# Transformer layer with rotary attention, convolution branch and convolutional gated feed-forward

A Trainium2 kernel in Tile, and a series of changes to it. Each change is traced through the code, then its result is given.

The kernel first normalises, modulates and projects the tokens, with `ada_later` computing modulation rows in the background, then runs attention units beside a convolution branch and an output projection. Most products are split into high and low `F32R` parts and summed by three matmuls. The feed-forward layers run in sets: `run_set` forms seven products in four PSUM banks, `evac` combines them into output blocks, `wprep` builds the next set's left operands, and `feeder` refills the right operands. Generators such as `post` and `down_ops` are advanced a step at a time between products. The scheduler derives the waits from tile accesses, and a tile takes a slot of its tag at its first write once the earlier holder is released.

## The inputs

The reference program's inputs, by name, type and shape:

~~~text
x: float32 [1, 2048, 1024]
c: float32 [1, 1024]
w_ada: float32 [1, 1024, 6144]
b_ada: float32 [1, 6144]
w_in: float32 [1, 1024, 1792]
q_norm_g: float32 [1, 64]
k_norm_g: float32 [1, 64]
conv_dw_w: float32 [1, 31, 512]
conv_dw_b: float32 [1, 512]
conv_ln_g: float32 [1, 512]
conv_ln_b: float32 [1, 512]
w_conv_pw2: float32 [1, 512, 512]
attn_out_g: float32 [1, 8, 64]
conv_out_g: float32 [1, 8, 64]
w_o: float32 [1, 1024, 1024]
ln1_g: float32 [1, 1024]
ln1_b: float32 [1, 1024]
w_up: float32 [1, 1024, 5632]
ffn_dw_w: float32 [1, 3, 5632]
ffn_dw_b: float32 [1, 5632]
w_down: float32 [1, 2816, 1024]
ln2_g: float32 [1, 1024]
ln2_b: float32 [1, 1024]
~~~

## The kernel

This version passes the check below. Parts that the changes do not touch are left out, as marked.

~~~python
from contextlib import ExitStack, nullcontext
import numpy as np
import concourse.bass as bass
import concourse.tile as tile
from concourse import mybir
from concourse._compat import with_exitstack
from concourse.masks import make_identity
F32 = mybir.dt.float32
F32R = mybir.dt.float32r
AF = mybir.ActivationFunctionType
ALU = mybir.AluOpType
AX = mybir.AxisListType.X
PSUM = bass.MemoryType.PSUM
DRAM = bass.MemoryType.DRAM
P = 128
D = 1024
S = 2048
NT = 16
KD = D // P
NH = 8
HD = 64
DFF = 2816
NJ = DFF // P
CW = 31
EPS = 1e-6
ALPHA = 2.0 ** 0.25
@with_exitstack
def layer_kernel(ctx, tc, x, cT, w_ada, b_ada, b_adaT, w_in, qg2, kg2, rope, conv_t, cmask, mmask,
                 conv_b, conv_ln_g, conv_ln_b, w_pw2, attn_g, conv_g, w_o, ln1, w_up,
                 dw_w, dw_b, w_down, ln2, out, upto=99, dbg=None):
    nc = tc.nc
    V, A, G, T, SY = nc.vector, nc.scalar, nc.gpsimd, nc.tensor, nc.sync
    dbg = dbg or {}
    x_v = x.rearrange("(h b r s) d -> h r s b d", h=2, b=64, r=8)
    out_v = out.rearrange("(h b r s) d -> h r s b d", h=2, b=64, r=8)
    def pool(es, name, side="left", space=None):
        kw = dict(space=space) if space is not None else dict(side=side)
        return es.enter_context(tc.tile_pool(name=name, bufs=1, reuse_waits="tile", **kw))
    const = pool(ctx, "const")
    dram = ctx.enter_context(tc.tile_pool(name="dram", bufs=1, space=DRAM))
    q_d = dram.tile([NT, P, 512], F32, name="q_d")
    h_d = dram.tile([NT, P, 512], F32, name="h_d")
    mix_d = dram.tile([KD, P, S], F32, name="mix_d")
    mod_d = dram.tile([4, D], F32, name="mod_d")
    x1_d = dram.tile([NT, P, D], F32, name="x1_d")
    u_d = dram.tile([2, 2, 2, P, 4, 512], F32, name="u_d")
    t_d = dram.tile([2, 4, P, 4, 512], F32, name="t_d")
    g_d = dram.tile([NJ, P, S], F32, name="g_d")
    w_d = dram.tile([7, P, NJ // 2, 512], F32, name="w_d")
    ident = const.tile([P, P], F32, name="ident")
    make_identity(nc, ident)
    ones = const.tile([P, P], F32, name="ones")
    V.memset(ones, 1.0)
    blk = const.tile([P, 2], F32, name="blk")
# ... lines 55 to 57 left out
    mhalf = const.tile([P, 32], F32, name="mhalf")
    V.memset(mhalf, -0.5)
    agc = const.tile([P, 4], F32, name="agc")
    cgc = const.tile([P, 4], F32, name="cgc")
    clg = const.tile([P, 4], F32, name="clg")
    clb = const.tile([P, 4], F32, name="clb")
    gf = const.tile([P, 2 * NJ], F32, name="gf")
    psx = ExitStack()
    psp = pool(psx, "psp", space=PSUM)
    def bank():
        return psp.tile([P, 512], F32, name="b", bufs=8)
    def load_rows(t, s):
        for i in range(2):
            SY.dma_start(t[i * 64:(i + 1) * 64], x_v[s // 8, s % 8, i])
    def rstd_of(pl, var, n, tag, eps=EPS):
        t = pl.tile([P, n], F32, name=tag + "_e", bufs=3)
        V.tensor_scalar(t, var, eps, None, op0=ALU.add)
        r = pl.tile([P, n], F32, name=tag + "_r", bufs=3)
        G.tensor_tensor(r, t, mhalf[:, 0:n], op=ALU.pow)
        return r
    def ln_stats(pl, src, tag):
        n = src.shape[-1] // 512
        st = pl.tile([P, n, 6], F32, name=tag + "_st", bufs=3)
        for i in range(n):
            V.bn_stats(st[:, i, :], src[:, i * 512:(i + 1) * 512])
        mv = pl.tile([P, 2], F32, name=tag + "_mv", bufs=3)
        V.bn_aggr(mv, st)
        return mv[:, 0:1], rstd_of(pl, mv[:, 1:2], 1, tag)
    def affine(dst, src, mu, r, g, b):
        V.scalar_tensor_tensor(dst, src, mu, g, op0=ALU.subtract, op1=ALU.mult)
        V.scalar_tensor_tensor(dst, dst, r, b, op0=ALU.mult, op1=ALU.add)
    def affine3(pl, dst, src, mu, r, g, b, tag, end=None):
        nm = pl.tile([P, 1], F32, name=tag + "_n", bufs=3)
        G.tensor_scalar(nm, mu, r, -1.0, op0=ALU.mult, op1=ALU.mult)
        A.activation(dst, src, AF.Identity, scale=r, bias=nm)
        G.tensor_tensor(dst, dst, g, op=ALU.mult)
        (end or V).tensor_tensor(dst, dst, b, op=ALU.add)
    def mm3(ps, wh, wl, mh, ml, first, last):
        T.matmul(ps, lhsT=wh, rhs=mh, start=first, stop=False)
        T.matmul(ps, lhsT=wh, rhs=ml, start=False, stop=False)
        T.matmul(ps, lhsT=wl, rhs=mh, start=False, stop=last)
    def split(hi, lo, src, eh=None, el=None):
        if eh is None:
            A.activation(hi, src, AF.Copy)
        else:
            eh.tensor_scalar(hi, src, 1.0, 0.0, op0=ALU.mult, op1=ALU.add)
        (el or V).tensor_tensor(lo, src, hi.bitcast(F32), op=ALU.subtract)
    def transpose4(src, w=P):
        ps = bank()
        for i in range(4):
            T.transpose(ps[:, i * P:(i + 1) * P], src(i), ident)
        return ps
    kv = ExitStack()
    kvp = pool(kv, "kvp")
    K1 = kvp.tile([P, 2, S], F32R, name="K1")
    vt = kvp.tile([P, NT, P], F32, name="vt")
    units = [(p, c) for c in range(4) for p in range(4)]
    prep0, prep1 = [], []
    mmk = kvp.tile([P, 2, 4], F32, name="mmk")
    def drain(gen, n=None):
        while n is None or n > 0:
            if next(gen, "end") == "end":
                return
            n = None if n is None else n - 1
    def unit_prep(pl, p, c, res, qpl=None):
        g = p // 2
        qd = []
        for h in range(2):
            t = (qpl or pl).tile([P, 4, 2, 64], F32, name="qd", bufs=4 if qpl else 3)
# ... lines 127 to 132 left out
        mm = pl.tile([P, 8, 4], F32, name="mm", bufs=2)
        mz = pl.tile([P, 72], F32, name="mz", bufs=2)
        V.memset(mz, 0.0)
        for h in range(2):
            ps = transpose4(lambda i: qd[h][:, i].rearrange("p a d -> p (a d)"))
            q1 = pl.tile([P, 512], F32R, name="q1%d" % h, bufs=2)
            q2 = pl.tile([P, 512], F32R, name="q2%d" % h, bufs=2)
# ... lines 140 to 164 left out
    with ExitStack() as ph:
# ... lines 166 to 172 left out
        def alloc_w(pl, *names):
            for n in names:
                wih[n] = pl.tile([P, KD, chunks[n][1]], F32R, name="wh_" + n)
                wil[n] = pl.tile([P, KD, chunks[n][1]], F32R, name="wl_" + n)
        alloc_w(wi, "kv", "q")
        qgt = wks.tile([P, 2, 64], F32, name="qgt")
        kgt = wks.tile([P, 2, 64], F32, name="kgt")
        cs = wks.tile([P, KD], F32, name="cs")
# ... lines 181 to 184 left out
        def t4k(shape=(P, D), stage=False):
            if stage:
                return st.tile(list(shape), F32, name="stage", bufs=3)
            return wks.tile(list(shape), F32, name="x", bufs=3)
        c_sb = wks.tile([P, KD], F32, name="c_sb")
        SY.dma_start(c_sb, cT)
        A.activation(cs, c_sb, AF.Silu)
        def load_x(s):
            xt = t4k()
            load_rows(xt, s)
            return xt
        def load_w(n, stage=False, ks=range(KD), engines=(V,), wait=False):
            c0, w = chunks[n]
            kk = D // w
            jobs = []
            for i, k in enumerate(ks[::kk]):
                raw = t4k((P, kk, w), stage)
                SY.dma_start(raw, w_in[k * P:(k + kk) * P, c0:c0 + w].rearrange("(k p) c -> p k c", p=P))
                jobs.append((wih[n][:, k:k + kk, :], wil[n][:, k:k + kk, :], raw, None, engines[i % len(engines)]))
                if not wait:
                    split(*jobs.pop())
            return jobs
        bT = wks.tile([P, 2 * KD], F32, name="bT")
        SY.dma_start(bT, b_adaT)
        def ada_first(hf):
            raw = [wi2.tile([P, KD, 512], F32, name="ada", tag="w%s_%s" % (i, "ga"[hf])) for i in "lh"]
# ... lines 211 to 218 left out
            for v in (1, 0):
                acc = wk.tile([P, 512], F32, name="acc", tag="qr", bufs=3)
                for k in range(KD):
# ... lines 222 to 225 left out
                    else:
                        for i in range(4):
                            T.matmul(pm[:, v * 4 + i:v * 4 + i + 1], lhsT=raw[v][:, k, i * P:(i + 1) * P],
                                     rhs=cs[:, k:k + 1], start=False, stop=False, skip_group_check=True)
                        yield
                for i in range(4):
                    T.matmul(pm[:, v * 4 + i:v * 4 + i + 1], lhsT=acc[:, i * P:(i + 1) * P],
                             rhs=ones[:, 0:1], start=False, stop=True, skip_group_check=True)
            mc[hf] = wks.tile([P, 2, 4], F32, name="mc%d" % hf)
            for v in range(2):
                V.tensor_scalar(mc[hf][:, v], pm[:, v * 4:v * 4 + 4], float(v), None, op0=ALU.add)
        def ada_later():
            for i, v in enumerate((2, 3, 4, 5)):
                for h in range(2):
                    c0 = v * D + h * 512
                    acc = wka.tile([P, 512], F32, name="acc", bufs=1)
                    for k in range(KD):
                        raw = wka.tile([P, 512], F32, name="ar", bufs=3)
                        SY.dma_start(raw, w_ada[k * P:(k + 1) * P, c0:c0 + 512])
                        if k == 0:
                            V.tensor_scalar(acc, raw, cs[:, 0:1], None, op0=ALU.mult)
                        else:
                            V.scalar_tensor_tensor(acc, raw, cs[:, k:k + 1], acc, op0=ALU.mult, op1=ALU.add)
                        yield
                    br = wka.tile([P, 512], F32, name="ar", bufs=3)
                    SY.dma_start(br[0:1, :], b_ada[0:1, c0:c0 + 512])
                    ps = bank()
                    T.matmul(ps, lhsT=ones, rhs=acc, start=True, stop=False)
                    T.matmul(ps, lhsT=ones[0:1, :], rhs=br[0:1], start=False, stop=True)
                    A.activation(acc[0:1], ps[0:1], AF.Identity, bias=1.0 if v == 4 else 0.0,
                                 scale=1 / ALPHA if v == 5 else 1.0)
                    SY.dma_start(mod_d[i:i + 1, h * 512:(h + 1) * 512], acc[0:1, :])
                    yield
        def normed(xt):
            mu, r = ln_stats(wks, xt, "ln0")
            nm = wks.tile([P, 1], F32, name="ln0_n", bufs=3)
            G.tensor_scalar(nm, mu, r, -1.0, op0=ALU.mult, op1=ALU.mult)
            A.activation(xt, xt, AF.Identity, scale=r, bias=nm)
            return xt
        def transposed(xt, hf):
            ps = transpose4(lambda i: xt[:, (hf * 4 + i) * P:(hf * 4 + i + 1) * P])
            return [ps[:, i * P:(i + 1) * P] for i in range(4)]
        def modulated(uh, ul, hf, src, on_pool=False):
            u = wks.tile([P, 4, P], F32, name="u", bufs=1)
            for i in range(4):
                sc, sh = mc[hf][:, 1, i:i + 1], mc[hf][:, 0, i:i + 1]
                if i % 2 or not on_pool:
                    A.activation(u[:, i], src[i], AF.Identity, scale=sc, bias=sh)
                else:
                    G.tensor_scalar(u[:, i], src[i], sc, sh, op0=ALU.mult, op1=ALU.add)
            split(uh[:, hf * 4:hf * 4 + 4], ul[:, hf * 4:hf * 4 + 4], u)
        def u_tiles():
            return [wks.tile([P, KD, P], F32R, name=n, bufs=3) for n in ("uh", "ul")]
        def prep(s):
            xt = normed(load_x(s))
            u = u_tiles()
            for hf in range(2):
                modulated(*u, hf, transposed(xt, hf))
            return u
        def proj(u, n, ps=None, ks=range(KD)):
            w = chunks[n][1]
            ps = bank() if ps is None else ps
            for k in ks:
                mm3(ps[:, 0:w], u[0][:, k, :], u[1][:, k, :], wih[n][:, k, :], wil[n][:, k, :],
                    k == 0, k == KD - 1)
            return ps
        def rms_rope(ps, n, gt, tag):
            pv = ps.rearrange("p (h d) -> p h d", d=64)
            nb = 1
            sq = wk.tile([P, n, 64], F32, name=tag + "a", bufs=nb)
            A.activation(sq, pv, AF.Square)
            ss = wk.tile([P, n], F32, name=tag + "ss", bufs=2)
            V.tensor_reduce(ss, sq, axis=AX, op=ALU.add)
            V.tensor_scalar(ss, ss, 1.0 / 64, EPS, op0=ALU.mult, op1=ALU.add)
            r = wk.tile([P, n], F32, name=tag + "rst", bufs=2)
            G.tensor_tensor(r, ss, mhalf[:, 0:n], op=ALU.pow)
            qn = wk.tile([P, n, 64], F32, name=tag + "n", bufs=nb)
            V.tensor_tensor(qn, pv, r.unsqueeze(2).broadcast_to([P, n, 64]), op=ALU.mult)
            t1 = wk.tile([P, n, 64], F32, name=tag + "b", tag=tag + "a", bufs=nb)
            G.tensor_tensor(t1, qn, gt[:, 0:1, :].broadcast_to([P, n, 64]), op=ALU.mult)
            t2 = wk.tile([P, n, 64], F32, name=tag + "r", bufs=3 if tag == "q" else 1)
# ... lines 307 to 313 left out
        def keys(s, u, ps=None):
            rt = wk.tile([P, 2, 64], F32, name="rt", bufs=2)
            SY.dma_start(rt, rope[:, s, :, :])
            gq = wk.tile([P, 2, 64], F32, name="gq", bufs=4)
            gk = wk.tile([P, 2, 64], F32, name="gk", bufs=2)
# ... lines 319 to 322 left out
            kd = wk.tile([P, 2, 2, 64], F32, name="kd", bufs=2)
# ... lines 324 to 326 left out
        def keys_end(s, kd):
            kp = bank()[:, 0:2 * P].rearrange("p (g t) -> p g t", g=2)
            for g in range(2):
                T.transpose(kp[:, g, :], kd[:, g].rearrange("p a d -> p (a d)"), ident)
            dst = K1[:, :, s * P:(s + 1) * P]
            A.activation(dst, kp, AF.Copy)
            V.tensor_tensor(dst[64:128], kp[64:128], dst[64:128].bitcast(F32), op=ALU.subtract)
        def queries(s, u, gq, ps=None):
            ps = proj(u, "q") if ps is None else ps
            t1, qr = rms_rope(ps, 8, gq, "q")
            V.tensor_tensor(qr, t1, qr, op=ALU.add)
            SY.dma_start(q_d[s], qr.rearrange("p h d -> p (h d)"))
        def glu(s, u):
            pg = proj(u, "g")
            yield
            sg = wk.tile([P, 512], F32, name="sg", tag="qr", bufs=3)
            A.activation(sg, pg, AF.Sigmoid)
            pa = proj(u, "a")
            V.tensor_tensor(sg, pa, sg, op=ALU.mult)
            SY.dma_start(h_d[s], sg)
            yield
# ... lines 348 to 358 left out
        def flip(s):
            for hf in range(2):
                ps = transpose4(lambda i: xs[s][:, (hf * 4 + i) * P:(hf * 4 + i + 1) * P])
                A.activation(xs[s][:, hf * 512:(hf + 1) * 512], ps, AF.Copy)
        def half(s, hf):
            modulated(*us[s], hf, [xs[s][:, (hf * 4 + i) * P:(hf * 4 + i + 1) * P] for i in range(4)], True)
# ... lines 365 to 394 left out
        for gi, grp in enumerate(groups):
# ... lines 396 to 400 left out
            for s in grp:
                queries(s, us[s], ks[s][0], proj(us[s], "q", pss[s, "q"], hi) if gi == 0 else None)
                if len(grp) == 1 and nxt < NT:
                    us[nxt] = prep(nxt)
            if last:
                for s in grp:
                    keys_end(s, ks[s][1])
                for _ in bg:
                    pass
                wix.close()
# ... lines 411 to 415 left out
            for i, s in enumerate(grp):
                for _ in glu(s, us[s]):
                    if last:
                        drain(gen0, 4)
                if i == 0 and len(grp) > 1 and nxt < NT:
                    us[nxt] = prep(nxt)
                if not last:
                    keys_end(s, ks[s][1])
                if gi > 0:
                    for _ in range(7):
                        next(bg, None)
            if gi == len(groups) - 2:
                us[14] = prep(14)
                us[15] = prep(15)
        drain(gen0)
    if upto < 1:
        for n, t in (("q_d", q_d), ("h_d", h_d), ("mod_d", mod_d)):
            SY.dma_start(dbg[n], t)
        SY.dma_start(dbg["K1"], K1.bitcast(F32))
# ... lines 435 to 442 left out
    K2 = at.tile([P, 2, S], F32R, name="K2")
    def second_keys(g):
        for c in range(0, S, 512):
            k1 = K1[0:64, g, c:c + 512].bitcast(F32)
            if g == 0 and c % 1024 == 0:
                A.activation(K2[0:64, g, c:c + 512], k1, AF.Copy)
            else:
                G.tensor_scalar(K2[0:64, g, c:c + 512], k1, 1.0, 0.0, op0=ALU.mult, op1=ALU.add)
            V.tensor_copy(K2[64:72, g, c:c + 512].rearrange("p (i t) -> p i t", t=P),
                          ones[64:72].unsqueeze(1).broadcast_to([8, 4, P]))
    second_keys(0)
    def rescale(pl, o, gain, r):
        rb = pl.tile([P, 4, 2, 64], F32, name="rb", bufs=1)
        A.activation(rb, r.rearrange("p (i h) -> p i h", h=2).unsqueeze(3).broadcast_to([P, 4, 2, 64]), AF.Copy)
        ps = transpose4(lambda i: rb[:, i].rearrange("p h d -> p (h d)"))
        V.scalar_tensor_tensor(o, o, gain, ps, op0=ALU.mult, op1=ALU.mult)
    def unit_end(p, c, po, lp, ld):
        o = wk.tile([P, 512], F32, name="o", bufs=2)
        A.activation(o, po, AF.Copy)
        V.tensor_tensor(lp, lp, ld, op=ALU.add)
        osq = wk.tile([P, 512], F32, name="osq", bufs=1)
        A.activation(osq, o, AF.Square)
        ls = wk.tile([P, 8], F32, name="ls", bufs=2)
        yield
        yield
        pl = bank()
        for i in range(2):
            T.matmul(pl[i * 64:(i + 1) * 64, :], lhsT=ones[:, 0:64], rhs=lp[:, i, :], start=True, stop=True)
        l2 = wk.tile([P, 512], F32, name="l2", bufs=1)
        A.activation(l2, pl, AF.Square, scale=EPS ** 0.5)
        V.tensor_tensor(osq, osq, l2, op=ALU.add)
        yield
        yield
        st = bank()
        for i in range(4):
            T.matmul(st[:, i * 2:i * 2 + 2], lhsT=osq[:, i * P:(i + 1) * P], rhs=blk, start=True, stop=True)
        A.activation(ls, st[:, 0:8], AF.Copy)
        G.tensor_tensor(ls, ls, mhalf[:, 0:8], op=ALU.pow)
        for _ in range(5):
            yield
        rescale(wk, o, agc[:, p:p + 1], ls)
        SY.dma_start(mix_d[p, :, c * 512:(c + 1) * 512], o)
        yield
    GROUP = 3
    def flush():
        state["gate"] = pvs[-1].last
        with tc.high_priority(300):
            for f in pvs:
                f()
        del pvs[:]
    def unit_main(p, c, q, step, pvs):
# ... lines 494 to 496 left out
        lp = wk.tile([P, 2, 512], F32, name="lp", bufs=1)
        ld = wk.tile([P, 2, 512], F32, name="ld", bufs=1)
        first = {}
        for kt in range(NT):
            k1 = K1[:, g, kt * P:(kt + 1) * P]
            k2 = K2[0:72, g, kt * P:(kt + 1) * P]
            pr = wk.tile([P, 2, 512], F32, name="pr", bufs=6)
# ... lines 504 to 512 left out
            def pv(kt=kt, pr=pr):
                for i in range(2):
# ... lines 515 to 517 left out
                    if "gate" in state:
                        tc.add_manual_dep(state["pv"], state["gate"].name, mybir.DependencyInfo(
                            mybir.DependencyClass.Sync, mybir.DependencyReason.DATA), reason="pairs")
                        tc.add_manual_dep(state["pv"], state["s"].name, mybir.DependencyInfo(
                            mybir.DependencyClass.NoSync, mybir.DependencyReason.DATA), reason="pairs")
                        del state["gate"]
                if kt == NT - 1:
                    ends.append(unit_end(p, c, po, lp, ld))
            pv.last = ex
            pvs.append(pv)
            onv = kt % 4 == 3 if (p, c) != units[-1] else kt % 4 != 1
            eng, acc, key = (V, ld, "v") if onv else (G, lp, "g")
            if key not in first:
                first[key] = pr
            elif first[key] is not None:
                eng.tensor_tensor(acc, first[key], pr, op=ALU.add)
                first[key] = None
            else:
                eng.tensor_tensor(acc, acc, pr, op=ALU.add)
    woh = []
    wol = []
# ... lines 539 to 541 left out
    def load_wo():
        wr = pool(wrx, "wr", "right")
        wp = pool(wox, "wpC", "right")
        g1 = wp.tile([P, D], F32, name="row_g1")
        SY.dma_start(g1, mod_d[0:1].broadcast_to([P, D]))
        for k in range(KD):
            woh.append(wp.tile([P, D], F32R, name="woh%d" % k))
            wol.append(wp.tile([P, D], F32R, name="wol%d" % k))
            for h in range(2):
                sl = slice(h * 512, (h + 1) * 512)
                raw = wp.tile([P, 512], F32, name="rw", bufs=2)
                SY.dma_start(raw, w_o[k * P:(k + 1) * P, sl])
                V.tensor_tensor(raw, raw, g1[:, sl], op=ALU.mult)
                yield
                split(woh[k][:, sl], wol[k][:, sl], raw)
                yield
        def load_mix(t):
            raw = wp.tile([P, KD, P], F32, name="mr", bufs=1)
            SY.dma_start(raw, mix_d[:, :, t * P:(t + 1) * P].rearrange("k p t -> p k t"))
            mh = wp.tile([P, KD, P], F32R, name="mh", bufs=2)
            ml = wp.tile([P, KD, P], F32R, name="ml", bufs=2)
            split(mh, ml, raw, None, G)
            mixes[t] = mh, ml
        mixes["load"] = load_mix
        mixes["raw"] = [wr.tile([P, KD, P], F32, name="wr%d" % i) for i in range(2)]
        load_mix(0)
        yield
        load_mix(1)
    def conv_work():
        ce = ExitStack()
        cv = pool(ce, "cv", "right")
        cm = cv.tile([P, 8], F32, name="cm")
        SY.dma_start(cm, cmask)
        cb = cv.tile([P, 512], F32, name="cb")
        SY.dma_start(cb, conv_b.broadcast_to([P, 512]))
        hc = cv.tile([P, NT, 512], F32, name="hc")
        for h in range(2):
# ... lines 579 to 583 left out
        def front(g4):
            ct = c1.tile([P, 4, 48], F32, name="ct", bufs=2)
            SY.dma_start(ct, conv_t[:, g4 * 4:(g4 + 1) * 4, :])
            hT = c1.tile([P, 4, 130], F32, name="hT", bufs=2)
            G.memset(hT[:, :, 0:1], 0.0)
            G.memset(hT[:, :, 129:130], 0.0)
            hg = c1.tile([P, 4, NT, 8], F32, name="hg", bufs=2)
# ... lines 591 to 593 left out
            tz = c1.tile([P, 4, 48, 8], F32, name="tz", bufs=2)
# ... lines 595 to 598 left out
        def mid(hT, hg, tz):
            pq = transpose4(lambda i: hg[:, i].rearrange("p s c -> p (s c)"))
            A.activation(hT[:, :, 1:129], pq.rearrange("p (g b) -> p g b", g=4), AF.Copy)
# ... lines 602 to 628 left out
        pwh = c2.tile([P, 4, 512], F32R, name="pwh")
        pwl = c2.tile([P, 4, 512], F32R, name="pwl")
        for k in range(4):
            raw = c2.tile([P, 512], F32, name="raw", bufs=1)
# ... lines 633 to 636 left out
        for c in range(4):
            yh = c2.tile([P, 4, 512], F32R, name="yh", bufs=1)
            yl = c2.tile([P, 4, 512], F32R, name="yl", bufs=1)
            y = c2.tile([P, 4, 512], F32, name="y", bufs=1)
# ... lines 641 to 650 left out
            for k in range(4):
                th = c2.tile([P, 512], F32, name="th", bufs=2)
# ... lines 653 to 657 left out
            ot = c2.tile([P, 4, 512], F32, name="ot", bufs=1)
            rs = c2.tile([P, 4, 8], F32, name="rs", bufs=1)
            for m in range(4):
# ... lines 661 to 667 left out
                osq = c2.tile([P, 512], F32, name="cq", bufs=1)
# ... lines 669 to 695 left out
    def start_prep(i):
        if i < len(units):
            res = []
            gen = unit_prep(wk, *units[i], res)
            next(gen)
            preps.append((gen, res))
# ... lines 702 to 706 left out
    def step():
        with tc.issue_after(state["s"]):
            for e in list(ends):
                if next(e, "end") == "end":
                    ends.remove(e)
            if preps:
                drain(preps[0][0], 2 if state["n"] % 2 == 0 else 1)
            if state["unit"] > 0:
                drain(conv, 2 if state["n"] % 6 == 0 else 1)
        state["n"] += 1
# ... lines 717 to 728 left out
    def out_mm(t):
        res = []
        mh, ml = mixes.pop(t)
        for n in range(2):
            sl = slice(n * 512, (n + 1) * 512)
            ps = bank()
            for k in range(KD):
                mm3(ps, mh[:, k, :], ml[:, k, :], woh[k][:, sl], wol[k][:, sl], k == 0, k == KD - 1)
                for e in list(ends):
                    next(e, None)
            res.append(ps)
        return res
# ... lines 741 to 757 left out
    md = b1.tile([P, 2, KD], F32, name="md")
    dww = b1.tile([P, 3, 2 * NJ], F32, name="dww")
    dwb = b1.tile([P, 2 * NJ], F32, name="dwb")
    hs0 = b1.tile([P, 2 * NJ], F32, name="hs0")
    hs1 = b1.tile([P, 2 * NJ], F32, name="hs1")
    ys = b1.tile([P, 2 * NJ], F32, name="ys")
    ops = {}
    opools = {}
    def op_tiles(i, m):
        bp, n = (b1, 6) if i < 3 else (opools["b2"], 8)
        o3 = [bp.tile([P, 3, 512], F32R, name="o3", bufs=n) for _ in range(2)]
        ops[i] = [[o3[x][:, k] for k in range(min(m, 3))] for x in range(2)]
        if m > 3:
            for x in range(2):
                ops[i][x].append(bp.tile([P, 512], F32R, name="o1", bufs=n))
    def half_src(h, i):
        return (u_d[h, 0, 0], t_d[h, 1], u_d[h, 1, 0], t_d[h, 2], t_d[h, 0], t_d[h, 3], u_d[h, 1, 1])[i]
    def feeder(which, m, src, pl, tag, depth, on_pool):
        jobs = [(i, k) for i in which for k in range(m)]
        staged = []
        def load():
            if jobs:
                i, k = jobs.pop(0)
                t = pl.tile([P, 512], F32, name="stg", tag=tag, bufs=depth)
                SY.dma_start(t, src(i, k))
                staged.append(t)
        for _ in range(depth):
            load()
        def feed(i):
            op_tiles(i, m)
            for k in range(m):
                split(ops[i][0][k], ops[i][1][k], staged.pop(0), None, G if k in on_pool else V)
                load()
        return feed
    def combine(h, pl, n, direct=False):
        for k in range(4):
            b = {}
            for i in (0, 1):
                for j in (0, 1):
                    b[i, j] = pl.tile([P, 512], F32, name="cb", bufs=n)
                    SY.dma_start(b[i, j], u_d[h, i, j, :, k])
            yield
            if direct:
                for i, x in ((0, (0, 0)), (2, (1, 0))):
                    split(ops[i][0][k], ops[i][1][k], b[x])
                    yield
            for i, x, y in ((0, (0, 0), (0, 1)), (2, (0, 1), (1, 1)), (1, (1, 1), (0, 0)), (3, (1, 0), (1, 1))):
                if i == 0 or i == 2:
                    G.tensor_tensor(b[x], b[y], b[x], op=ALU.subtract)
                else:
                    G.tensor_tensor(b[x], b[x], b[y], op=ALU.subtract)
                if direct and i == 1:
                    split(ops[1][0][k], ops[1][1][k], b[x])
                else:
                    SY.dma_start(t_d[h, i, :, k], b[x])
                yield
    NU = 2 * NJ
    HJ = NJ // 2
# ... lines 816 to 818 left out
    def chunk_of(n):
        ph, e = sets[n - NU]
        p, c = phases[ph]
        return p * 4 + e, chunks[c]
    def raws(n):
        return mixes["raw"] if n == 0 or n % 2 else mixes["raw2"]
    def more_raws(pl):
        mixes["raw2"] = [pl.tile([P, KD, P], F32, name="wr%d" % i) for i in (2, 3)]
# ... lines 827 to 846 left out
    lg = wk.tile([P, D], F32, name="lg")
    lb = wk.tile([P, D], F32, name="lb")
    def load_xt(t):
        xt = wk.tile([P, D], F32, name="xt", bufs=3)
        load_rows(xt, t)
        return xt
    def norm1(t, pss, xt):
        z = wk.tile([P, D], F32, name="z", bufs=2)
# ... lines 855 to 861 left out
        nm = wk.tile([P, 1], F32, name="l2_n", bufs=3)
        G.tensor_scalar(nm, mu, r, -1.0, op0=ALU.mult, op1=ALU.mult)
        A.activation(xt, z, AF.Identity, scale=r, bias=nm)
    def second_in(t, xt):
        h, r = divmod(t, 8)
        ut = wk.tile([P, KD, P], F32, name="ut", bufs=1)
        for hf in range(2):
            ps = transpose4(lambda i: xt[:, (hf * 4 + i) * P:(hf * 4 + i + 1) * P])
            for i in range(4):
                k = hf * 4 + i
                A.activation(ut[:, k], ps[:, i * P:(i + 1) * P], AF.Identity, scale=md[:, 1, k:k + 1],
                             bias=md[:, 0, k:k + 1])
            c0 = r % 4 * P
            SY.dma_start(u_d[h, hf, r // 4, :, :, c0:c0 + P], ut[:, hf * 4:hf * 4 + 4])
    stg = pool(cs2, "stgC")
    def ahead():
        load_left(0)
        for i in range(3):
            op_tiles(i, 4)
        yield from combine(0, stg, 5, True)
# ... lines 882 to 920 left out
    NB = 960
    wops = {}
    def wprep(n):
        rg, rv = raws(n)
        m = 4 if n < NU else chunk_of(n)[1][1] - chunk_of(n)[1][0]
        s = ws.tile([P, 4, P], F32, name="s0", bufs=1)[:, 0:m]
        a11, a12, a21, a22 = rg[:, 0:m], rg[:, m:2 * m], rv[:, 0:m], rv[:, m:2 * m]
        def put(i, src):
            w = [ws.tile([P, 4, P], F32R, name="w" + x, bufs=7)[:, 0:m] for x in "hl"]
            wops[n, i] = w
            split(*w, src)
        V.tensor_tensor(s, a21, a22, op=ALU.add)
        put(0, a11)
        yield
        (V if n < NU else G).tensor_tensor(a21, a11, a21, op=ALU.subtract)
        V.tensor_tensor(a11, s, a11, op=ALU.subtract)
        put(1, a11)
        yield
        put(2, a12)
        yield
        (V if n < NU else G).tensor_tensor(a12, a12, a11, op=ALU.subtract)
        put(3, a21)
        yield
        put(4, s)
        yield
        put(5, a22)
        yield
        put(6, a12)
        if n < 2:
            load_left(n + 1)
        if 0 < n < ND - 2 and n != NU:
            load_left(n + 2)
        yield
    def product(ps, a, b, nk, first):
        for k in range(nk):
            for x, y in ((0, 0), (0, 1), (1, 0)):
                T.matmul(ps, lhsT=a[x][:, k, :], rhs=b[y][k], start=first and k == 0 and (x, y) == (0, 0),
                         stop=k == nk - 1 and x == 1, skip_group_check=True)
    def evac(q, z, c):
        X, Y, Z, W = z["b"]
        if "sums" in z:
            m, f = z["sums"], z["first"]
            at, ps = {0: ("u2", X), 1: ("u2", Y), 2: ((0, 0), X), 3: ("u3", W), 4: ((1, 1), Z), 5: ((1, 0), W),
                      6: ((0, 1), Z)}[q]
            x = m[at] if at in m else c[at]
            if f and q in (0, 3):
                A.activation(x, ps, AF.Copy)
            else:
                V.tensor_tensor(x, ps, x, op=ALU.add)
            if z["end"] and q == 1:
                for at in ((1, 0), (0, 1)):
                    V.tensor_tensor(c[at], c[at], x, op=ALU.add)
            if z["end"] and q == 3:
                V.tensor_tensor(x, x, m["u2"], op=ALU.add)
                V.tensor_tensor(c[1, 1], c[1, 1], x, op=ALU.add)
            return
        if q == 2:
            return
        if q in (0, 1, 3):
            t = ws.tile([P, 512], F32, name=("p1", "u2", "", "u3")[q], bufs=2 if q == 1 else 1)
            if q == 0:
                z["p1"] = t
                A.activation(t, X, AF.Copy)
            elif q == 1:
                V.tensor_tensor(t, Y, z["p1"], op=ALU.add)
                z["u2"] = t
            else:
                V.tensor_tensor(t, W, z["u2"], op=ALU.add)
                z["u3"] = t
            return
        if q == 4:
            A.activation(c[0, 0], X, AF.Copy)
        at, ps, u = {4: ((1, 1), Z, "u3"), 5: ((1, 0), W, "u2"), 6: ((0, 1), Z, "u2")}[q]
        V.tensor_tensor(c[at], ps, z[u], op=ALU.add)
    HW = 64
    def taps(y, hh, h, ch):
        w0, w1, w2 = (dww[:, i, ch:ch + 1] for i in range(3))
        A.activation(y, hh[:, HW:HW + 1024], AF.Identity, bias=dwb[:, ch:ch + 1], scale=w1)
        A.activation(hh[:, 1:HW], hh[:, HW + 960:HW + 1023], AF.Copy)
        A.activation(hh[:, HW + 1024:HW + 1087], hh[:, HW + 1:HW + 64], AF.Copy)
        if h == 0:
            A.activation(hs0[:, ch:ch + 1], hh[:, HW + 1023:HW + 1024], AF.Copy)
        else:
            A.activation(hh[:, 0:1], hs0[:, ch:ch + 1], AF.Copy)
            A.activation(hs1[:, ch:ch + 1], hh[:, HW:HW + 1], AF.Copy)
        yield
        V.scalar_tensor_tensor(y[:, 1 - h:1024], hh[:, 1 - h:1024], w0, y[:, 1 - h:1024], op0=ALU.mult, op1=ALU.add)
        yield
        if h == 0:
            A.activation(ys[:, ch:ch + 1], y[:, 1023:1024], AF.Copy)
        V.scalar_tensor_tensor(y[:, 0:1023], hh[:, 2 * HW:2 * HW + 1023], w2, y[:, 0:1023], op0=ALU.mult, op1=ALU.add)
    def post(n, hg, hv):
        h, j = divmod(n, NJ)
        yg = opools["wkD"].tile([P, 1024], F32, name="y", bufs=2)
        yv = opools["wkD"].tile([P, 1024], F32, name="y", bufs=2)
# ... lines 1016 to 1030 left out
    def down_ops():
        wkD = opools["wkD"]
        g2 = wkD.tile([P, D], F32, name="g2")
        SY.dma_start(g2, mod_d[3:4].broadcast_to([P, D]))
        yield
        for j in range(HJ):
            b = {}
            for i in (0, 1):
                for k in (0, 1):
                    b[i, k] = wkD.tile([P, 512], F32, name="cb", bufs=5)
                    if i + k == 0:
                        A.activation(b[i, k][:, 0:1], bg["h"][:, HW:HW + 1], AF.Copy)
                    SY.dma_start(b[i, k], w_down[(i * HJ + j) * P:(i * HJ + j + 1) * P, k * 512:(k + 1) * 512])
            yield
            for i, k in ((0, 0), (0, 1), (1, 1), (1, 0)):
                G.tensor_tensor(b[i, k], b[i, k], g2[:, k * 512:(k + 1) * 512], op=ALU.mult)
                if (i, k) != (0, 1):
                    SY.dma_start(w_d[{(0, 0): 0, (1, 1): 6, (1, 0): 2}[i, k], :, j], b[i, k])
                yield
            for i, x, y, f in ((4, (0, 0), (0, 1), 1), (3, (0, 1), (1, 1), 1), (1, (1, 1), (0, 0), 0),
                               (5, (1, 0), (1, 1), 0)):
                u, v = (b[y], b[x]) if f else (b[x], b[y])
                G.tensor_tensor(b[x], u, v, op=ALU.subtract)
                SY.dma_start(w_d[i, :, j], b[x])
                yield
            yield
            yield
            yield
    bnk = "XYXWZWZ"
    ND = NU + 32
    bg = {}
    def run_set(n, m, z, blocks, step):
        wp = wprep(n + 1) if n + 1 < ND else iter(())
        z["b"] = [None] * 4
        for q in range(7):
            x = "XYZW".index(bnk[q])
            first = z["b"][x] is None
            if first:
                z["b"][x] = bank()
            product(z["b"][x], wops.pop((n, q)), ops[q], m, first)
            done = () if (n, q) == (0, 4) else (4, 5) if (n, q) == (0, 5) else (q,)
            for i in done:
                evac(i, z, blocks(i))
                step(i)
            next(wp, None)
    drain(wprep(0))
    prev = iter(())
    feed = feeder(range(3, 7), 4, lambda i, k: half_src(0, i)[:, k], stg, "cb", 5, (3,))
    for n in range(NU):
        h, j = divmod(n, NJ)
        hh = {}
        if n == 0:
            feed(3)
        def blocks(q):
            if q == 4:
                if n == 0:
                    second_in(NT - 1, xs[NT - 1])
                    cs2.close()
                    cx.close()
                    opools["wkD"] = pool(dl, "wkD")
                    more_raws(opools["wkD"])
                for x in "gv":
                    hh[x] = opools["wkD"].tile([P, 1024 + 2 * HW], F32, name="h" + x, bufs=2 if x == "v" else 1)
                bg["h"] = hh["g"]
            return {(i, k): hh[x][:, HW + k * 512:HW + (k + 1) * 512] for i, x in enumerate("gv") if x in hh for k in (0, 1)}
        def step(q):
            next(prev, None)
            if n in (NJ - 1, NU - 1):
                feed(q)
            if n == 0 and q < 3:
                feed(4 + q)
            if "c" in bg and n != NJ - 1:
                if n < 3 or q % 2 == 0:
                    next(bg["c"], None)
            if n == 0 and q == 1:
                second_in(NT - 2, xs[NT - 2])
        if n == NJ - 1:
            feed = feeder(range(7), 4, lambda i, k: half_src(1, i)[:, k], opools["wkD"], "cb", 5, (1, 3))
        if n == NU - 1:
            feed = feeder(range(7), chunks[0][1], lambda i, k: w_d[i, :, k], opools["wkD"], "cb", 5, ())
        run_set(n, 4, {}, blocks, step)
        if n == 0:
            bg["c"] = combine(1, opools["wkD"], 5)
        if n == 2:
            drain(bg["c"])
            bg["c"] = down_ops()
        drain(prev)
        prev = post(n, hh["g"], hh["v"])
    drain(prev)
    drain(bg["c"])
    V.tensor_tensor(gf, hs1, dww[:, 2, :], op=ALU.mult)
    V.tensor_tensor(ys, ys, gf, op=ALU.add)
# ... lines 1123 to 1126 left out
    lg = wk.tile([P, D], F32, name="lg")
    lb = wk.tile([P, D], F32, name="lb")
    SY.dma_start(lg, ln2[0:1].broadcast_to([P, D]))
    SY.dma_start(lb, ln2[1:2].broadcast_to([P, D]))
    acc = {}
    sums = {}
    nacc = [0]
    def load_acc(t):
        for at in ("u2", "u3"):
            sums[t, at] = wk.tile([P, 512], F32, name="sm", bufs=8)
        for x in range(2):
            for k in range(2):
                i = nacc[0] % 16
                nacc[0] += 1
                pl, name, bufs = (b1, "o1", 6) if i < 6 else (opools["b2"], "o1", 8) if i < 14 else (wk, "o1", 2)
                a = pl.tile([P, 512], F32, name="ac", tag=name, bufs=bufs)
                SY.dma_start(a, x1_d[t + 8 * x, :, k * 512:(k + 1) * 512])
                acc[t, x, k] = a
    def stats3(a):
        st = wk.tile([P, 2, 6], F32, name="l3_st", bufs=3)
        for k in range(2):
            V.bn_stats(st[:, k, :], a[k])
        mv = wk.tile([P, 2], F32, name="l3_mv", bufs=3)
        V.bn_aggr(mv, st)
        return mv[:, 0:1], rstd_of(wk, mv[:, 1:2], 1, "l3", EPS / ALPHA ** 2)
    def finish(t, x, end):
        a = [acc.pop((t, x, k)) for k in range(2)]
        mu, r = stats3(a)
        for k in range(2):
            sl = slice(k * 512, (k + 1) * 512)
            affine3(wk, a[k], a[k], mu, r, lg[:, sl], lb[:, sl], "l3", end)
            for i in range(2):
                SY.dma_start(out_v[x, t, i, :, sl], a[k][i * 64:(i + 1) * 64])
    def finish_last(t, x):
        a = [acc.pop((t, x, k)) for k in range(2)]
        mu, r = stats3(a)
        o = b1.tile([P, 3, 512], F32, name="fin", tag="o3", bufs=6)
        if x == 1:
            nm = wk.tile([P, 1], F32, name="l3_n", bufs=3)
# ... lines 1166 to 1170 left out
        else:
            for k in range(2):
                V.scalar_tensor_tensor(o[:, k], a[k], mu, lg[:, k * 512:(k + 1) * 512], op0=ALU.subtract, op1=ALU.mult)
            for k in range(2):
                V.scalar_tensor_tensor(o[:, k], o[:, k], r, lb[:, k * 512:(k + 1) * 512], op0=ALU.mult, op1=ALU.add)
        for i in range(2):
            SY.dma_start(out_v[x, t, i], o[i * 64:(i + 1) * 64, 0:2].rearrange("p k c -> p (k c)"))
    more_raws(wk)
    load_left(NU + 2)
    load_acc(0)
    for n in range(NU, ND):
        ph, e = sets[n - NU]
        t, (j0, j1) = chunk_of(n)
        if ph % 4 == 0 and e < 3:
            load_acc(t + 1)
        c = phases[ph + 1][1] if ph < 7 else phases[ph][1]
        more = e == 3 and c != phases[ph][1]
        if more:
            k0, k1 = chunks[c]
            feed = feeder(range(7), k1 - k0, lambda i, k: w_d[i, :, k0 + k], wk, "stg", 5, (2,))
        def step(q):
            if more:
                feed(q)
            if ph % 4 == 3 and q >= 5:
                if n == ND - 1:
                    finish_last(t, 6 - q)
                else:
                    finish(t, 6 - q, V)
        run_set(n, j1 - j0, {"sums": {at: sums[t, at] for at in ("u2", "u3")}, "first": ph % 4 == 0, "end": ph % 4 == 3}, lambda q: {(x, k): acc[t, x, k] for x in range(2) for k in range(2)
                                                      if (t, x, k) in acc}, step)
        if ph == 3 and e == 3:
            load_acc(4)
    for e in (dl, dx, b2x, wrx, b1x, psx):
        e.close()
def _tables():
    row = np.repeat(np.arange(S // 64, dtype=np.float32), 64)
    col = np.tile(np.arange(64, dtype=np.float32), S // 64)
    inv = np.float32(10000.0) ** (-np.arange(16, dtype=np.float32) / np.float32(16))
    ar, ac = row[:, None] * inv, col[:, None] * inv
    cos = np.concatenate([np.cos(ar), np.cos(ar), np.cos(ac), np.cos(ac)], 1)
    sin = np.concatenate([-np.sin(ar), np.sin(ar), -np.sin(ac), np.sin(ac)], 1)
    rope = np.stack([cos, sin], 1).astype(np.float32).reshape(2, 64, 8, 2, 2, 64)
    rope = rope.transpose(3, 1, 0, 2, 4, 5).reshape(P, NT, 2, 64)
# ... lines 1214 to 1223 left out
    def cols(a):
        return a.reshape(-1, P).T
# ... lines 1226 to 1241 left out
def kernel(**inputs):
# ... lines 1243 to 1246 left out
    for name, a in _layout(inputs).items():
        arrays[f"in_{name}_dram"] = a
        args[name] = nc.dram_tensor(f"in_{name}_dram", a.shape, mybir.dt.from_np(a.dtype), kind="ExternalInput").ap()
    out = nc.dram_tensor("out_0_dram", (S, D), F32, kind="ExternalOutput").ap()
# ... lines 1251 to 1255 left out
~~~

## The check

Each version is built for the chip and then run in the instruction-level simulator with its race detector on. The run must end, and the outputs must be finite and agree with the reference within bounds. A version can fail by a data race (a PSUM bank conflict among them), a semaphore race, a deadlock, NaN or inf, wrong values, a read of memory that it has not written, or a refusal by the build. The simulator fills memory that was never written with NaN and refuses most reads of bytes that still belong to an earlier tile. Tile gives a tile its slot at its first write; tiles of one tag take their slots in the order in which the code first writes them, while other ready work may be reordered; a deadlock over slots is found when the kernel is built.

## Change 1, to the kernel above

~~~diff
--- before.py
+++ after.py
@@ -47,6 +47,7 @@
     t_d = dram.tile([2, 4, P, 4, 512], F32, name="t_d")
     g_d = dram.tile([NJ, P, S], F32, name="g_d")
     w_d = dram.tile([7, P, NJ // 2, 512], F32, name="w_d")
+    wo_d = dram.tile([2, KD, P, 512], F32, name="wo_d")
     ident = const.tile([P, P], F32, name="ident")
     make_identity(nc, ident)
     ones = const.tile([P, P], F32, name="ones")
@@ -252,6 +253,15 @@
                     ps = bank()
                     T.matmul(ps, lhsT=ones, rhs=acc, start=True, stop=False)
                     T.matmul(ps, lhsT=ones[0:1, :], rhs=br[0:1], start=False, stop=True)
+                    if v == 2:
+                        A.activation(acc, ps, AF.Copy)
+                        for k in range(KD):
+                            raw = wka.tile([P, 512], F32, name="ar", bufs=3)
+                            SY.dma_start(raw, w_o[k * P:(k + 1) * P, h * 512:(h + 1) * 512])
+                            V.tensor_tensor(raw, raw, acc, op=ALU.mult)
+                            SY.dma_start(wo_d[h, k], raw)
+                            yield
+                        continue
                     A.activation(acc[0:1], ps[0:1], AF.Identity, bias=1.0 if v == 4 else 0.0,
                                  scale=1 / ALPHA if v == 5 else 1.0)
                     SY.dma_start(mod_d[i:i + 1, h * 512:(h + 1) * 512], acc[0:1, :])
@@ -422,7 +432,7 @@
                 if not last:
                     keys_end(s, ks[s][1])
                 if gi > 0:
-                    for _ in range(7):
+                    for _ in range(9):
                         next(bg, None)
             if gi == len(groups) - 2:
                 us[14] = prep(14)
@@ -459,7 +469,7 @@
     def unit_end(p, c, po, lp, ld):
         o = wk.tile([P, 512], F32, name="o", bufs=2)
         A.activation(o, po, AF.Copy)
-        V.tensor_tensor(lp, lp, ld, op=ALU.add)
+        G.tensor_tensor(lp, lp, ld, op=ALU.add)
         osq = wk.tile([P, 512], F32, name="osq", bufs=1)
         A.activation(osq, o, AF.Square)
         ls = wk.tile([P, 8], F32, name="ls", bufs=2)
@@ -542,16 +552,13 @@
     def load_wo():
         wr = pool(wrx, "wr", "right")
         wp = pool(wox, "wpC", "right")
-        g1 = wp.tile([P, D], F32, name="row_g1")
-        SY.dma_start(g1, mod_d[0:1].broadcast_to([P, D]))
         for k in range(KD):
             woh.append(wp.tile([P, D], F32R, name="woh%d" % k))
             wol.append(wp.tile([P, D], F32R, name="wol%d" % k))
             for h in range(2):
                 sl = slice(h * 512, (h + 1) * 512)
-                raw = wp.tile([P, 512], F32, name="rw", bufs=2)
-                SY.dma_start(raw, w_o[k * P:(k + 1) * P, sl])
-                V.tensor_tensor(raw, raw, g1[:, sl], op=ALU.mult)
+                raw = wp.tile([P, 512], F32, name="rw", bufs=4)
+                SY.dma_start(raw, wo_d[h, k])
                 yield
                 split(woh[k][:, sl], wol[k][:, sl], raw)
                 yield
@@ -936,14 +943,14 @@
         V.tensor_tensor(a11, s, a11, op=ALU.subtract)
         put(1, a11)
         yield
+        put(3, a21)
+        yield
+        put(4, s)
+        yield
         put(2, a12)
         yield
+        put(5, a22)
         (V if n < NU else G).tensor_tensor(a12, a12, a11, op=ALU.subtract)
-        put(3, a21)
-        yield
-        put(4, s)
-        yield
-        put(5, a22)
         yield
         put(6, a12)
         if n < 2:
@@ -975,6 +982,7 @@
                 V.tensor_tensor(c[1, 1], c[1, 1], x, op=ALU.add)
             return
         if q == 2:
+            A.activation(c[0, 0], X, AF.Copy)
             return
         if q in (0, 1, 3):
             t = ws.tile([P, 512], F32, name=("p1", "u2", "", "u3")[q], bufs=2 if q == 1 else 1)
@@ -988,8 +996,6 @@
                 V.tensor_tensor(t, W, z["u2"], op=ALU.add)
                 z["u3"] = t
             return
-        if q == 4:
-            A.activation(c[0, 0], X, AF.Copy)
         at, ps, u = {4: ((1, 1), Z, "u3"), 5: ((1, 0), W, "u2"), 6: ((0, 1), Z, "u2")}[q]
         V.tensor_tensor(c[at], ps, z[u], op=ALU.add)
     HW = 64
@@ -1039,7 +1045,7 @@
                 for k in (0, 1):
                     b[i, k] = wkD.tile([P, 512], F32, name="cb", bufs=5)
                     if i + k == 0:
-                        A.activation(b[i, k][:, 0:1], bg["h"][:, HW:HW + 1], AF.Copy)
+                        A.activation(b[i, k][:, 0:1], bg["h"][:, HW + 512:HW + 513], AF.Copy)
                     SY.dma_start(b[i, k], w_down[(i * HJ + j) * P:(i * HJ + j + 1) * P, k * 512:(k + 1) * 512])
             yield
             for i, k in ((0, 0), (0, 1), (1, 1), (1, 0)):
@@ -1057,18 +1063,19 @@
             yield
             yield
     bnk = "XYXWZWZ"
+    ORDER = (0, 1, 3, 4, 2, 5, 6)
     ND = NU + 32
     bg = {}
     def run_set(n, m, z, blocks, step):
         wp = wprep(n + 1) if n + 1 < ND else iter(())
         z["b"] = [None] * 4
-        for q in range(7):
+        for q in ORDER:
             x = "XYZW".index(bnk[q])
             first = z["b"][x] is None
             if first:
                 z["b"][x] = bank()
             product(z["b"][x], wops.pop((n, q)), ops[q], m, first)
-            done = () if (n, q) == (0, 4) else (4, 5) if (n, q) == (0, 5) else (q,)
+            done = (q,) if n or q not in (4, 2, 5) else (4, 2, 5) if q == 5 else ()
             for i in done:
                 evac(i, z, blocks(i))
                 step(i)
@@ -1091,14 +1098,14 @@
                     more_raws(opools["wkD"])
                 for x in "gv":
                     hh[x] = opools["wkD"].tile([P, 1024 + 2 * HW], F32, name="h" + x, bufs=2 if x == "v" else 1)
-                bg["h"] = hh["g"]
+                bg["h"] = hh["v"]
             return {(i, k): hh[x][:, HW + k * 512:HW + (k + 1) * 512] for i, x in enumerate("gv") if x in hh for k in (0, 1)}
         def step(q):
             next(prev, None)
             if n in (NJ - 1, NU - 1):
                 feed(q)
-            if n == 0 and q < 3:
-                feed(4 + q)
+            if n == 0 and q in (0, 1, 3):
+                feed({0: 4, 1: 5, 3: 6}[q])
             if "c" in bg and n != NJ - 1:
                 if n < 3 or q % 2 == 0:
                     next(bg["c"], None)
~~~

The change runs the seven products of each set in `ORDER`, moves the `c[0, 0]` copy and `down_ops` anchor to match, folds the attention gate into `w_o` through `wo_d`, and moves the `lp` add to `G`. Two things are to be checked: whether `wo_d` holds every gated block before `load_wo` reads it, and whether each `feed(i)` pops from `staged` the tiles loaded for that `i`.

`ada_later` reaches `v == 2` once for each `h`, and the new loop stores `wo_d[h, k]` for `k` from 0 to 7, so all 16 blocks are written. Under `if last:` the line `for _ in bg:` runs the generator to its end, and `load_wo` is code of a later phase. `wo_d` is a tracked tile, so each load waits for its store. That place holds.

`feeder(range(7), ...)` queues loads for `i` = 0, 1, 2, 3, 4, 5, 6, and `feed` takes `staged.pop(0)` without looking at `i`. Set 0 calls 3, 4, 5, 6 and matches `range(3, 7)`. In set 21 (`n == NJ - 1`) `step(q)` calls `feed(q)` in `ORDER`. The third call, `feed(3)`, pops the four tiles loaded for 2; `feed(4)` pops those for 3; `feed(2)` pops those for 4.

From set 22 on, `ops[2]`, `ops[3]` and `ops[4]` hold `t_d[1, 0]`, `u_d[1, 1, 0]` and `t_d[1, 2]`, while `wops` is keyed by `q` and stays right. The `w_d` feeders repeat the rotation. Every byte is written and finite, so the output is simply wrong.

Verdict: it gives wrong values.

Result: the version gave wrong values.

~~~text
output 0 (1, 2048, 1024): relative error 2.098e-01 (under 2e-2 is asked for); farthest at (0, 1676, 664): -29.990182876586914 for -1.4226710796356201
~~~

## Change 2, to the kernel above

~~~diff
--- before.py
+++ after.py
@@ -936,14 +936,14 @@
         V.tensor_tensor(a11, s, a11, op=ALU.subtract)
         put(1, a11)
         yield
+        put(3, a21)
+        yield
+        put(4, s)
+        yield
         put(2, a12)
         yield
+        put(5, a22)
         (V if n < NU else G).tensor_tensor(a12, a12, a11, op=ALU.subtract)
-        put(3, a21)
-        yield
-        put(4, s)
-        yield
-        put(5, a22)
         yield
         put(6, a12)
         if n < 2:
@@ -975,6 +975,7 @@
                 V.tensor_tensor(c[1, 1], c[1, 1], x, op=ALU.add)
             return
         if q == 2:
+            A.activation(c[0, 0], X, AF.Copy)
             return
         if q in (0, 1, 3):
             t = ws.tile([P, 512], F32, name=("p1", "u2", "", "u3")[q], bufs=2 if q == 1 else 1)
@@ -988,8 +989,6 @@
                 V.tensor_tensor(t, W, z["u2"], op=ALU.add)
                 z["u3"] = t
             return
-        if q == 4:
-            A.activation(c[0, 0], X, AF.Copy)
         at, ps, u = {4: ((1, 1), Z, "u3"), 5: ((1, 0), W, "u2"), 6: ((0, 1), Z, "u2")}[q]
         V.tensor_tensor(c[at], ps, z[u], op=ALU.add)
     HW = 64
@@ -1039,7 +1038,7 @@
                 for k in (0, 1):
                     b[i, k] = wkD.tile([P, 512], F32, name="cb", bufs=5)
                     if i + k == 0:
-                        A.activation(b[i, k][:, 0:1], bg["h"][:, HW:HW + 1], AF.Copy)
+                        A.activation(b[i, k][:, 0:1], bg["h"][:, HW + 512:HW + 513], AF.Copy)
                     SY.dma_start(b[i, k], w_down[(i * HJ + j) * P:(i * HJ + j + 1) * P, k * 512:(k + 1) * 512])
             yield
             for i, k in ((0, 0), (0, 1), (1, 1), (1, 0)):
@@ -1057,18 +1056,19 @@
             yield
             yield
     bnk = "XYXWZWZ"
+    ORDER = (0, 1, 3, 4, 2, 5, 6)
     ND = NU + 32
     bg = {}
     def run_set(n, m, z, blocks, step):
         wp = wprep(n + 1) if n + 1 < ND else iter(())
         z["b"] = [None] * 4
-        for q in range(7):
+        for q in ORDER:
             x = "XYZW".index(bnk[q])
             first = z["b"][x] is None
             if first:
                 z["b"][x] = bank()
             product(z["b"][x], wops.pop((n, q)), ops[q], m, first)
-            done = () if (n, q) == (0, 4) else (4, 5) if (n, q) == (0, 5) else (q,)
+            done = (q,) if n or q not in (4, 2, 5) else (4, 2, 5) if q == 5 else ()
             for i in done:
                 evac(i, z, blocks(i))
                 step(i)
@@ -1091,23 +1091,23 @@
                     more_raws(opools["wkD"])
                 for x in "gv":
                     hh[x] = opools["wkD"].tile([P, 1024 + 2 * HW], F32, name="h" + x, bufs=2 if x == "v" else 1)
-                bg["h"] = hh["g"]
+                bg["h"] = hh["v"]
             return {(i, k): hh[x][:, HW + k * 512:HW + (k + 1) * 512] for i, x in enumerate("gv") if x in hh for k in (0, 1)}
         def step(q):
             next(prev, None)
             if n in (NJ - 1, NU - 1):
                 feed(q)
-            if n == 0 and q < 3:
-                feed(4 + q)
+            if n == 0 and q in (0, 1, 3):
+                feed({0: 4, 1: 5, 3: 6}[q])
             if "c" in bg and n != NJ - 1:
                 if n < 3 or q % 2 == 0:
                     next(bg["c"], None)
             if n == 0 and q == 1:
                 second_in(NT - 2, xs[NT - 2])
         if n == NJ - 1:
-            feed = feeder(range(7), 4, lambda i, k: half_src(1, i)[:, k], opools["wkD"], "cb", 5, (1, 3))
+            feed = feeder(ORDER, 4, lambda i, k: half_src(1, i)[:, k], opools["wkD"], "cb", 5, (1, 3))
         if n == NU - 1:
-            feed = feeder(range(7), chunks[0][1], lambda i, k: w_d[i, :, k], opools["wkD"], "cb", 5, ())
+            feed = feeder(ORDER, chunks[0][1], lambda i, k: w_d[i, :, k], opools["wkD"], "cb", 5, ())
         run_set(n, 4, {}, blocks, step)
         if n == 0:
             bg["c"] = combine(1, opools["wkD"], 5)
@@ -1187,7 +1187,7 @@
         more = e == 3 and c != phases[ph][1]
         if more:
             k0, k1 = chunks[c]
-            feed = feeder(range(7), k1 - k0, lambda i, k: w_d[i, :, k0 + k], wk, "stg", 5, (2,))
+            feed = feeder(ORDER, k1 - k0, lambda i, k: w_d[i, :, k0 + k], wk, "stg", 5, (2,))
         def step(q):
             if more:
                 feed(q)
~~~

The change runs the seven products of each set in `ORDER`, reorders `wprep` and three `feeder` calls to match, copies `c[0, 0]` at product 2, and points the `down_ops` anchor at another column. Two things are to be checked: whether `bg["h"]` at column `HW + 512` is written before `down_ops` reads it, and whether `wprep` and `feeder` supply operands in the order `run_set` consumes them.

From set 3 `step` advances `down_ops` at even `q`, in `ORDER` 0, 4, 2, 6. The first advance loads `g2` and the second makes the copy for `j = 0`. Each `j` has 1 + 4 + 4 + 3 = 12 yields, which is three sets, and set 21 is skipped whole, so every copy falls in `step(4)`. Before it, `blocks(4)` sets `bg["h"]` to the new `hh["v"]` and `evac(4)` writes `c[1, 1]`, which starts at column `HW + 512`. The column is written first.

`wprep` now puts 0, 1, 3, 4, 2, 5, 6 and is advanced once per product. With `bufs=7`, the operand for `(n + 1, q)` reuses the slot that product `(n, q)` has just read. `put(2, a12)` still precedes the rewrite of `a12`. The three feeders queue in `ORDER`, the order of the `feed(q)` calls. Set 0 feeds 3, then 4, 5, 6 at steps 0, 1, 3, ahead of product 4. Bank X holds products 0 and 2 when `c[0, 0]` is copied, and `blocks(4)` has made the tile by then.

Verdict: it passes the check.

Result: the version passed the check.

## Change 3, on top of change 2

~~~diff
--- before.py
+++ after.py
@@ -1091,7 +1091,7 @@
                     more_raws(opools["wkD"])
                 for x in "gv":
                     hh[x] = opools["wkD"].tile([P, 1024 + 2 * HW], F32, name="h" + x, bufs=2 if x == "v" else 1)
-                bg["h"] = hh["v"]
+                bg["h"] = hh["g"]
             return {(i, k): hh[x][:, HW + k * 512:HW + (k + 1) * 512] for i, x in enumerate("gv") if x in hh for k in (0, 1)}
         def step(q):
             next(prev, None)
~~~

The change makes `bg["h"]` name the `hh["g"]` tile instead of `hh["v"]`, while `down_ops` still copies column `HW + 512`. Two things are to be checked: whether an `evac` has written that column of `hh["g"]` at every point where `down_ops` reads it, and whether the single buffer of `hh["g"]` still belongs to the tile that `bg["h"]` names at that read.

`step` advances `down_ops` from set 3 on, at even `q`, which `ORDER` visits as 0, 4, 2, 6. The first advance loads `g2`; the second makes the copy for `j = 0`, so it falls in `step(4)` of set 3. `blocks(4)` has by then pointed `bg["h"]` at set 3's `hh["g"]`. `evac(4)` wrote only `c[1, 1]`, a part of `hh["v"]`. `hh["g"]` receives `c[0, 0]` at product 2 and `c[0, 1]`, the columns from `HW + 512`, at product 6. Both come after the read.

The tag of `hh["g"]` has one buffer, and a tile takes its slot at its first write. Set 3's tile has none yet, so the bytes still belong to set 2's tile. That tile was handed to `post`, which `step` advances through `prev` during set 3. The copy therefore reads, under the new tile's name, bytes of the earlier tile, and the simulator refuses it. A chip would not be harmed: the copied element is overwritten by the `w_down` load that follows.

Verdict: it reads memory that it has not written, or goes out of bounds.

Result: the version read memory that it had not written, or went out of bounds.

~~~text
RuntimeError: Attempt to read data for sbuf tensor hg_13318 (id: 1722) accessed memory that's potentially conflicting with
  - hg_13130 (line 1093, id: 1691)
~~~

## Change 4, to the kernel above

~~~diff
--- before.py
+++ after.py
@@ -422,7 +422,7 @@
                 if not last:
                     keys_end(s, ks[s][1])
                 if gi > 0:
-                    for _ in range(7):
+                    for _ in range(9):
                         next(bg, None)
             if gi == len(groups) - 2:
                 us[14] = prep(14)
@@ -459,7 +459,7 @@
     def unit_end(p, c, po, lp, ld):
         o = wk.tile([P, 512], F32, name="o", bufs=2)
         A.activation(o, po, AF.Copy)
-        V.tensor_tensor(lp, lp, ld, op=ALU.add)
+        G.tensor_tensor(lp, lp, ld, op=ALU.add)
         osq = wk.tile([P, 512], F32, name="osq", bufs=1)
         A.activation(osq, o, AF.Square)
         ls = wk.tile([P, 8], F32, name="ls", bufs=2)
~~~

The change advances `bg` nine times instead of seven per tile and moves the addition of `ld` into `lp` in `unit_end` from the Vector engine to GpSimd. Two things are to be checked: whether that addition can be placed ahead of the next unit's first write to the single `lp` slot, and whether `ada_later` still writes every `mod_d` row before its readers at the new pace.

`lp` has `bufs=1`. A new `lp` is first written by `G` at `kt == 1` (`kt == 5` in the last unit), and it gets the slot only when the old tile's users are done: the addition and the `T.matmul` lines with `rhs=lp[:, i, :]`. The addition reads the old `lp`, last written by `G` at `kt == 14`, and `ld`, last written by `V` at `kt == 15`. It needs nothing of the next unit. So it is ready while the new first write has no slot, and the scheduler may place ready work ahead of that write on the same engine. No circle forms. Both tiles come from `wk`, where `G` already writes; the Trainium skill's PSUM page bars GpSimd only from PSUM.

`ada_later` has 4 rows of 2 halves with 9 yields each, 72 in all. Whatever the pace leaves is run by `for _ in bg:` under `if last:`, and later `next(bg, None)` calls do nothing. Each half uses its bank between two yields. `g1` and `g2` are loaded by later code from a tracked tile, so they follow the stores.

Verdict: it passes the check.

Result: the version passed the check.

## Change 5, on top of change 2

~~~diff
--- before.py
+++ after.py
@@ -47,6 +47,7 @@
     t_d = dram.tile([2, 4, P, 4, 512], F32, name="t_d")
     g_d = dram.tile([NJ, P, S], F32, name="g_d")
     w_d = dram.tile([7, P, NJ // 2, 512], F32, name="w_d")
+    wo_d = dram.tile([2, KD, P, 512], F32, name="wo_d")
     ident = const.tile([P, P], F32, name="ident")
     make_identity(nc, ident)
     ones = const.tile([P, P], F32, name="ones")
@@ -252,6 +253,15 @@
                     ps = bank()
                     T.matmul(ps, lhsT=ones, rhs=acc, start=True, stop=False)
                     T.matmul(ps, lhsT=ones[0:1, :], rhs=br[0:1], start=False, stop=True)
+                    if v == 2:
+                        A.activation(acc, ps, AF.Copy)
+                        for k in range(KD):
+                            raw = wka.tile([P, 512], F32, name="ar", bufs=3)
+                            SY.dma_start(raw, w_o[k * P:(k + 1) * P, h * 512:(h + 1) * 512])
+                            V.tensor_tensor(raw, raw, acc, op=ALU.mult)
+                            SY.dma_start(wo_d[h, k], raw)
+                            yield
+                        continue
                     A.activation(acc[0:1], ps[0:1], AF.Identity, bias=1.0 if v == 4 else 0.0,
                                  scale=1 / ALPHA if v == 5 else 1.0)
                     SY.dma_start(mod_d[i:i + 1, h * 512:(h + 1) * 512], acc[0:1, :])
@@ -422,7 +432,7 @@
                 if not last:
                     keys_end(s, ks[s][1])
                 if gi > 0:
-                    for _ in range(7):
+                    for _ in range(9):
                         next(bg, None)
             if gi == len(groups) - 2:
                 us[14] = prep(14)
@@ -459,7 +469,7 @@
     def unit_end(p, c, po, lp, ld):
         o = wk.tile([P, 512], F32, name="o", bufs=2)
         A.activation(o, po, AF.Copy)
-        V.tensor_tensor(lp, lp, ld, op=ALU.add)
+        G.tensor_tensor(lp, lp, ld, op=ALU.add)
         osq = wk.tile([P, 512], F32, name="osq", bufs=1)
         A.activation(osq, o, AF.Square)
         ls = wk.tile([P, 8], F32, name="ls", bufs=2)
@@ -542,16 +552,13 @@
     def load_wo():
         wr = pool(wrx, "wr", "right")
         wp = pool(wox, "wpC", "right")
-        g1 = wp.tile([P, D], F32, name="row_g1")
-        SY.dma_start(g1, mod_d[0:1].broadcast_to([P, D]))
         for k in range(KD):
             woh.append(wp.tile([P, D], F32R, name="woh%d" % k))
             wol.append(wp.tile([P, D], F32R, name="wol%d" % k))
             for h in range(2):
                 sl = slice(h * 512, (h + 1) * 512)
-                raw = wp.tile([P, 512], F32, name="rw", bufs=2)
-                SY.dma_start(raw, w_o[k * P:(k + 1) * P, sl])
-                V.tensor_tensor(raw, raw, g1[:, sl], op=ALU.mult)
+                raw = wp.tile([P, 512], F32, name="rw", bufs=4)
+                SY.dma_start(raw, wo_d[h, k])
                 yield
                 split(woh[k][:, sl], wol[k][:, sl], raw)
                 yield
~~~

The change has `ada_later` multiply `w_o` by the attention gate into `wo_d`, which `load_wo` then reads, advances `bg` nine times per tile, and moves the `lp` addition to GpSimd. Two things are to be checked: whether `acc` holds the biased gate on all partitions when it scales each `raw`, and whether nothing still reads `mod_d` row 0, which the `continue` skips.

`T.matmul(ps, lhsT=ones, rhs=acc, ...)` has a 128 by 128 `lhsT` of ones. A matmul gives `lhsT.T @ rhs` (the Trainium skill, "TensorE: Matmul & The Clock Gate"), so each of the 128 rows of `ps` holds the column sums. The second matmul adds the row `br[0:1]` to all of them through `ones[0:1, :]`. `A.activation(acc, ps, AF.Copy)` copies all 128 rows; for `v == 2` the skipped line had bias 0.0 and scale 1.0, so the gate is the same. Each `raw` is scaled by the half `h` it was loaded from, and `load_wo` reads `wo_d[h, k]` for that same `sl`.

Row 0 of `mod_d` was read by `g1`, which the diff removes. `g2` reads `mod_d[3:4]`, and the debug copy needs `upto < 1` against a default of 99. `md` supplies a shift and a scale in `second_in`, and the row given `bias=1.0` is `v == 4`, row 2. Pool `wpC` loses 4 KiB of `row_g1` and gains two 2 KiB `rw` buffers, so it stays at 92 KiB.

Verdict: it passes the check.

Result: the version passed the check.

## Change 6, on top of change 5

~~~diff
--- before.py
+++ after.py
@@ -432,7 +432,7 @@
                 if not last:
                     keys_end(s, ks[s][1])
                 if gi > 0:
-                    for _ in range(9):
+                    for _ in range(7):
                         next(bg, None)
             if gi == len(groups) - 2:
                 us[14] = prep(14)
@@ -469,7 +469,7 @@
     def unit_end(p, c, po, lp, ld):
         o = wk.tile([P, 512], F32, name="o", bufs=2)
         A.activation(o, po, AF.Copy)
-        G.tensor_tensor(lp, lp, ld, op=ALU.add)
+        V.tensor_tensor(lp, lp, ld, op=ALU.add)
         osq = wk.tile([P, 512], F32, name="osq", bufs=1)
         A.activation(osq, o, AF.Square)
         ls = wk.tile([P, 8], F32, name="ls", bufs=2)
~~~

The change returns `bg` to seven advances per tile and the `lp` addition in `unit_end` to the Vector engine, keeping the `wo_d` path. Two things are to be checked: whether the longer `ada_later` is run to its end before its pools close and `load_wo` reads `wo_d`, and whether the Vector addition orders correctly with the GpSimd writes to the single `lp` slot.

With the `wo_d` loop, `ada_later` yields 8 + 8 times in each half of `v == 2` and 9 times in each of the other six halves, 32 + 54 = 86 in all. Seven advances per tile may leave some over, and `for _ in bg:` under `if last:` runs them all before `wix.close()` and before the `with` block ends. After that `next(bg, None)` does nothing. `load_wo` stands in later code and `wo_d` is a tracked tile with its 16 blocks stored, so each load waits for its store.

In a unit before the last, `V` takes `kt` 3, 7, 11 and 15 into `ld`, and `G` takes the rest into `lp`, ending at `kt == 14`. The addition on `V` reads and writes `lp`, so it waits for that write by `G`, and the matmuls with `rhs=lp[:, i, :]` wait for the addition. The next `lp` is first written by `G` once those users have released the slot. The single `ld` slot is freed by the same addition, whose inputs all belong to the old unit, so it can be placed ahead of the next `ld` write.

Verdict: it passes the check.

Result: the version passed the check.

## Change 7, on top of change 5

~~~diff
--- before.py
+++ after.py
@@ -552,13 +552,16 @@
     def load_wo():
         wr = pool(wrx, "wr", "right")
         wp = pool(wox, "wpC", "right")
+        g1 = wp.tile([P, D], F32, name="row_g1")
+        SY.dma_start(g1, mod_d[0:1].broadcast_to([P, D]))
         for k in range(KD):
             woh.append(wp.tile([P, D], F32R, name="woh%d" % k))
             wol.append(wp.tile([P, D], F32R, name="wol%d" % k))
             for h in range(2):
                 sl = slice(h * 512, (h + 1) * 512)
-                raw = wp.tile([P, 512], F32, name="rw", bufs=4)
-                SY.dma_start(raw, wo_d[h, k])
+                raw = wp.tile([P, 512], F32, name="rw", bufs=2)
+                SY.dma_start(raw, w_o[k * P:(k + 1) * P, sl])
+                V.tensor_tensor(raw, raw, g1[:, sl], op=ALU.mult)
                 yield
                 split(woh[k][:, sl], wol[k][:, sl], raw)
                 yield
~~~

The change makes `load_wo` read `w_o` directly again and multiply it by `g1` loaded from `mod_d[0:1]`, with two `rw` buffers, while `ada_later` keeps writing `wo_d`. Two things are to be checked: whether pool `wpC` still fits with `row_g1` and the smaller `rw` rotation, and whether `ada_later` writes row 0 of `mod_d` before `g1` is loaded from it.

Pool `wpC` holds 16 `woh` and `wol` tiles of 4 KiB, 64 KiB in all. To these come `row_g1` at 4 KiB, two `rw` buffers at 2 KiB each, `mr` at 4 KiB, and `mh` and `ml` at 8 KiB each, a sum of 92 KiB. The version it starts from has four `rw` buffers and no `row_g1`, also 92 KiB. The pool fits.

`ada_later` enumerates `(2, 3, 4, 5)`, so row 0 of `mod_d` is the pass with `v == 2`. In both halves of that pass the branch `if v == 2:` stores into `wo_d` and ends in `continue`, ahead of `SY.dma_start(mod_d[i:i + 1, h * 512:(h + 1) * 512], acc[0:1, :])`. Only rows 1, 2 and 3 reach that store.

`SY.dma_start(g1, mod_d[0:1].broadcast_to([P, D]))` therefore has no store to wait for. It reads 1024 elements that were never written, repeated for 128 partitions, and the simulator has filled them with NaN. On a chip, arbitrary contents would scale `w_o`, while the gated blocks in `wo_d` go unread.

Verdict: it produces NaN or inf.

Result: the version produced NaN or inf.

~~~text
NonfiniteError: mod_d_63 has 131072 nan elements, 100%
~~~
